# A change to a kernel

A Trainium2 kernel in Tile. Each change is traced through the code before it is run; then its result is given, and at the end why.

## The inputs

From the reference program:

~~~python
D_MODEL = 1024
BATCH = 1
SEQ = 1024
DEPTH = 1
GRID_W = 64
N_Q_HEADS = 16
N_KV_HEADS = 4
HEAD_DIM = 64
ROPE_THETA = 10000.0
Q_BLOCK = 128
SSD_EXPAND = 2
D_INNER = SSD_EXPAND * D_MODEL
SSD_HEAD_DIM = 64
N_SSD_HEADS = D_INNER // SSD_HEAD_DIM
N_SSD_GROUPS = 4
D_STATE = 128
D_CONV = 5
CHUNK = 128
D_FF = 4 * D_MODEL
EPS = 1e-6
ATTN_Q_DIM = N_Q_HEADS * HEAD_DIM
ATTN_KV_DIM = N_KV_HEADS * HEAD_DIM
CONV_DIM = D_INNER + 2 * N_SSD_GROUPS * D_STATE
D_IN_PROJ = ATTN_Q_DIM + 2 * ATTN_KV_DIM + CONV_DIM + D_INNER + 2 * N_SSD_HEADS + 2 * D_MODEL
kernel_name = "hybrid_gqa_ssd_griffin_merge_block"
_drawn_inputs = setup_inputs
def setup_inputs(seed: int = 0) -> dict:
    key = jax.random.key(seed)
    ks = jax.random.split(key, 20)
    f32 = jnp.float32
    L = DEPTH
    nrm = lambda k, shape, s: jax.random.normal(k, shape, f32) * s
    x = jax.random.normal(ks[0], (BATCH, SEQ, D_MODEL), f32)
    c = jax.random.normal(ks[1], (BATCH, D_MODEL), f32)
    w_ada = nrm(ks[2], (L, D_MODEL, 6 * D_MODEL), 0.5 * D_MODEL ** -0.5)
    b_ada = nrm(ks[3], (L, 6 * D_MODEL), 0.02)
    norm1_w = 1.0 + nrm(ks[4], (L, D_MODEL), 0.02)
    norm2_w = 1.0 + nrm(ks[5], (L, D_MODEL), 0.02)
    w_in = nrm(ks[6], (L, D_MODEL, D_IN_PROJ), D_MODEL ** -0.5)
    q_norm_w = 1.0 + nrm(ks[7], (L, HEAD_DIM), 0.02)
    k_norm_w = 1.0 + nrm(ks[8], (L, HEAD_DIM), 0.02)
    conv_w = nrm(ks[9], (L, D_CONV, CONV_DIM), D_CONV ** -0.5)
    conv_b = nrm(ks[10], (L, CONV_DIM), 0.02)
    A_log = jnp.log(jax.random.uniform(ks[11], (L, 2, N_SSD_HEADS), f32, 1.0, 16.0))
    dt0 = jnp.exp(jax.random.uniform(ks[12], (L, 2, N_SSD_HEADS), f32, np.log(1e-3), np.log(1e-1)))
    dt_bias = dt0 + jnp.log(-jnp.expm1(-dt0))
    ssd_D = 1.0 + nrm(ks[13], (L, N_SSD_HEADS), 0.02)
    ssd_norm_w = 1.0 + nrm(ks[14], (L, D_INNER), 0.02)
    w_attn_out = nrm(ks[15], (L, ATTN_Q_DIM, D_MODEL), ATTN_Q_DIM ** -0.5)
    w_ssd_out = nrm(ks[16], (L, D_INNER, D_MODEL), D_INNER ** -0.5)
    w_o = nrm(ks[17], (L, D_MODEL, D_MODEL), D_MODEL ** -0.5)
    w_mlp1 = nrm(ks[18], (L, D_MODEL, D_FF), D_MODEL ** -0.5)
    w_mlp2 = nrm(ks[19], (L, D_FF, D_MODEL), D_FF ** -0.5)
    return {"x": x, "c": c, "w_ada": w_ada, "b_ada": b_ada, "norm1_w": norm1_w, "norm2_w": norm2_w,
            "w_in": w_in, "q_norm_w": q_norm_w, "k_norm_w": k_norm_w, "conv_w": conv_w, "conv_b": conv_b,
            "A_log": A_log, "dt_bias": dt_bias, "ssd_D": ssd_D, "ssd_norm_w": ssd_norm_w,
            "w_attn_out": w_attn_out, "w_ssd_out": w_ssd_out, "w_o": w_o,
            "w_mlp1": w_mlp1, "w_mlp2": w_mlp2}
def setup_inputs(seed=0):
    import zlib
    import numpy as np
    out = dict(_drawn_inputs(seed))
    spreads = {}
    factors = {'norm1_w': 8.0,
     'norm2_w': 6.209,
     'q_norm_w': 8.0,
     'k_norm_w': 8.0,
     'conv_b': 27.682,
     'ssd_D': 64.0,
     'ssd_norm_w': 30.634}
    for name, (base, spread) in spreads.items():
        noise = np.random.default_rng([zlib.crc32(name.encode()), seed]).standard_normal(out[name].shape)
        drawn = base * np.exp(spread * noise) if base else spread * noise
        out[name] = __import__('jax').numpy.asarray(drawn.astype(out[name].dtype))
    for name, factor in factors.items():
        out[name] = (out[name] * factor).astype(out[name].dtype)
    return out
~~~

## The kernel

This version passes the check below. Parts that the changes do not touch are left out, as marked.

~~~python
from contextlib import ExitStack
import numpy as np
import concourse.bass as bass
import concourse.tile as tile
from concourse import mybir
from concourse._compat import with_exitstack
F32 = mybir.dt.float32
F32R = mybir.dt.float32r
BF16 = mybir.dt.bfloat16
AF = mybir.ActivationFunctionType
ALU = mybir.AluOpType
AX = mybir.AxisListType
PSUM = bass.MemoryType.PSUM
DRAM = bass.MemoryType.DRAM
P = 128
S = 1024
D = 1024
NT = S // P
KT = D // P
NH = 16
NKV = 4
HD = 64
DI = 2048
NSH = 32
NG = 4
DFF = 4096
EPS = 1e-6
OFF_K, OFF_V, OFF_X, OFF_B, OFF_C = 1024, 1280, 1536, 3584, 4096
OFF_Z, OFF_DT, OFF_G = 4608, 6656, 6720
QKV_N = 400
GATES_EARLY = 12
LEAD2 = 0
ZEARLY = 2
DT0, DTS = 12, 5
MSTEP = 2
L2 = 2
L0 = 18
HELD = 2
LOG = (1, 3)
# ... lines 40 to 45 stand in the diff
CACC = 3
PADS = 4
YC = 1.7
PSX = 4
SC0, SC1 = 26, 3.5
GATES = 16 - 2 * len(GPOS)
M3 = {mybir.EngineType.PE}
M2 = {mybir.EngineType.PE}
LEAD3 = 400
BIG = 1.5 * 2.0 ** 15
BAR = 1e30
def weave(tc, *streams, lead=0):
    st = [[g, float(total), 0.0, i] for i, (g, total) in enumerate(streams)]
    while st:
        for s in sorted(st, key=lambda e: e[2] / e[1]):
            try:
                if s[3] == 0 and lead:
                    with tc.high_priority(offset=lead):
                        cost = next(s[0])
                else:
                    cost = next(s[0])
            except StopIteration:
                st.remove(s)
                break
            if cost is not None:
                s[2] += cost
                break
# ... lines 73 to 78 left out
def block(ctx: ExitStack, tc: tile.TileContext, ia, out, upto=99, dbg=None):
    nc = tc.nc
    V, A, G, T = nc.vector, nc.scalar, nc.gpsimd, nc.tensor
    dma = nc.sync.dma_start
    adma = nc.scalar.dma_start
    x_in = ia["x"][0]
    w_ada, w_in = ia["w_ada"][0], ia["w_in"][0]
    w_ao, w_so, w_o = ia["w_attn_out"][0], ia["w_ssd_out"][0], ia["w_o"][0]
    w1, w2 = ia["w_mlp1"][0], ia["w_mlp2"][0]
    b_ada = ia["b_ada"][0]
    dp = ctx.enter_context(tc.tile_pool(name="dram", bufs=1, space=DRAM))
    def dram(name, shape):
        return dp.tile(shape, F32, name=name, tag=name)
    q1_d = [dram(f"q1_{h}", [P, S]) for h in range(NH)]
    k1_d = [dram(f"k1_{g}", [P, S]) for g in range(NKV)]
    k2_d = [dram(f"k2_{g}", [P, S]) for g in range(NKV)]
    v1_d = [dram(f"v1_{g}", [P, NT, P]) for g in range(NKV)]
# ... lines 96 to 107 left out
    g_d = [dram(f"g_{i}", [D]) for i in range(2)]
    r_d = [[dram(f"r_{p}_{b}", [P, 512]) for b in range(8)] for p in range(DFF // P // 2)]
    h12_d = [[dram(f"h12_{q}_{j}", [P, 512]) for j in range(KT // 2)] for q in range(2)]
    x1_d = [dram(f"x1_{t}", [P, D]) for t in range(NT)]
    cp = ctx.enter_context(tc.tile_pool(name="const", bufs=1))
    masks = cp.tile([P, 5, P], F32, name="masks")
    dma(masks[:, 0], ia["masks"][:, 0])
    ident, GT, LT, LE, GE = (masks[:, i, :] for i in range(5))
# ... lines 116 to 118 left out
    vecT = cp.tile([P, 104], F32, name="vecT")
    CB0, N1, N2, SN, BA = 0, 24, 32, 40, 56
    sc = cp.tile([P, 8], F32, name="sc")
    modc = cp.tile([P, 4, 8], F32, name="modc")
    s1 = cp.tile([P, 8], F32, name="s1")
# ... lines 124 to 129 left out
    def bc(ap, shape):
        return ap.to_broadcast(shape)
    def tt(e, o, a, b, op):
        e.tensor_tensor(out=o, in0=a, in1=b, op=op)
    def rstd(pool, y, ss, n, k, e=V):
        v = pool.tile([P, 64], F32, name="rs_v", tag="rs_v", bufs=2)[:, :k]
        t = pool.tile([P, 64], F32, name="rs_t", tag="rs_t", bufs=2)[:, :k]
        e.tensor_scalar(out=v, in0=ss, scalar1=1.0 / n, scalar2=EPS, op0=ALU.mult, op1=ALU.add)
        A.activation(y, v, AF.Abs_reciprocal_sqrt)
        tt(e, t, v, y, ALU.mult)
        tt(e, t, t, y, ALU.mult)
        e.tensor_scalar(out=t, in0=t, scalar1=-0.5, scalar2=1.5, op0=ALU.mult, op1=ALU.add)
        tt(e, y, y, t, ALU.mult)
    def split(hi, lo, src, e_hi=None, e_lo=None):
        (e_hi or A.copy)(hi, src)
        tt(e_lo or V, lo, src, hi.bitcast(F32), ALU.subtract)
# ... lines 146 to 149 left out
    def load_w(src, shape=(KT, P), e_lo=None):
        raw = wp.tile([P, *shape], F32, name="wraw", tag="wraw")
        dma(raw, src)
        hi = wp.tile([P, *shape], F32R, name="whi", tag="whi")
        lo = wp.tile([P, *shape], F32R, name="wlo", tag="wlo")
        split(hi, lo, raw, e_lo=e_lo)
        return hi, lo
    def w_cols(w, c0, k0=0):
        return w[k0 * P:(k0 + KT) * P, c0:c0 + P].rearrange("(k p) c -> p k c", p=P)
    def gemm_cm(ps_pool, tag, wsrcs, ahi, alo, evac, bufs=None, pair=False, then=None, e_lo=None):
# ... lines 160 to 166 left out
        for i, half in order:
            if half == 0 and i + 1 < n and i + 1 not in ws:
                ws[i + 1] = load_w(wsrcs[i + 1], e_lo=e_lo)
            hi, lo = ws[i]
            if 1:
                ps = ps_pool.tile([P, 512], F32, name=tag, tag=tag, bufs=bufs)
                for k in range(KT):
                    T.matmul(ps, hi[:, k], ahi[k][half], start=k == 0, stop=False)
                    T.matmul(ps, hi[:, k], alo[k][half], start=False, stop=False)
                    T.matmul(ps, lo[:, k], ahi[k][half], start=False, stop=k == KT - 1)
                    yield 0.65
                evac(i, half, ps)
    def mod_acc(pool, sl, bufs=3, mb=2):
        acc = pool.tile([P, D], F32, name="macc", tag="macc", bufs=mb)
        for k in range(KT):
            wt = pool.tile([P, D], F32, name="wada", tag="wada", bufs=bufs)
            dma(wt, w_ada[k * P:(k + 1) * P, sl * D:(sl + 1) * D])
            if k == 0:
                V.tensor_scalar(out=acc, in0=wt, scalar1=sc[:, 0:1], scalar2=None, op0=ALU.mult)
            else:
                V.scalar_tensor_tensor(out=acc, in0=wt, scalar=sc[:, k:k + 1], in1=acc, op0=ALU.mult, op1=ALU.add)
            yield 1
        return acc
    def mod_col(acc, sl, mi, ps):
        for j in range(8):
            T.matmul(ps[:, j:j + 1], acc[:, j * P:(j + 1) * P], ones[:, 0:1], start=True, stop=True)
        tt(V, modc[:, mi], ps[:, 0:8], vecT[:, BA + sl * 8:BA + sl * 8 + 8], ALU.add)
    def scale_col(dst, mi, n0):
        V.scalar_tensor_tensor(out=dst, in0=modc[:, mi], scalar=1.0, in1=vecT[:, n0:n0 + 8], op0=ALU.add, op1=ALU.mult)
    hhi, hlo = act_tiles("h", KT)
    tws = ExitStack()
    twp = tws.enter_context(tc.tile_pool(name="tw", bufs=1, side="right", reuse_waits="tile"))
    def load_tw(n, srcs, e_lo=None):
        raw = twp.tile([P, 2, 512], F32, name="traw", tag="traw", bufs=2)
        c0 = 0
        for src in srcs:
            w = src.shape[1]
            dma(raw[:, :, c0:c0 + w], src.rearrange("(k p) c -> p k c", p=P))
            c0 += w
        hi = twp.tile([P, 2, 512], F32R, name="twh", tag="twh", bufs=5)
        lo = twp.tile([P, 2, 512], F32R, name="twl", tag="twl", bufs=5)
        split(hi[:, :, :n], lo[:, :, :n], raw[:, :, :n], e_lo=e_lo)
        return hi, lo
    def qkv_loads(g, e_lo=None):
        return [lambda kh=kh: load_tw(QKV_N, [w_in[kh * 256:(kh + 1) * 256, o:o + n] for o, n in (
            (256 * g, 256), (OFF_K + 64 * g, 64), (OFF_V + 64 * g, 64), (OFF_DT + 16 * g, 16))], e_lo) for kh in range(4)]
    psqs = ExitStack()
# ... lines 214 to 322 stand in the diff
                T.matmul(o, hlo[k][half][:, sl], hi[:, k % 2, :n], start=False, stop=k == KT - 1)
                if k % 2:
                    yield 6 * n / 2400.0
            evac(t, o)
        return nxt
    def z_loads(g):
        return [lambda kh=kh: load_tw(512, [w_in[kh * 256:(kh + 1) * 256, OFF_Z + g * 512:OFF_Z + (g + 1) * 512]])
                for kh in range(4)]
    def z_evac(g):
        def evac(t, ps):
            zs = twp.tile([P, 512], F32, name="zst", tag="zst", bufs=2)
            A.activation(zs, ps, AF.Silu)
            adma(z_d[g][:, t], zs)
        return evac
    def mod_stream(pool, psum, part):
        for sl, mi, gt in ((3, 2, None), (4, 3, None), (2, None, g_d[0]), (5, None, g_d[1]))[2 * part:2 * part + 2]:
            acc = yield from mod_acc(pool, sl, bufs=2, mb=1)
            if gt is None:
                mod_col(acc, sl, mi, psum())
            else:
                row = pool.tile([1, D], F32, name="grow", tag="wada", bufs=2)
                dma(row, b_ada[sl * D:(sl + 1) * D].unsqueeze(0))
                for hf in range(2):
                    ns = slice(hf * 512, (hf + 1) * 512)
                    ps = psum()
                    T.matmul(ps[0:1], ones[:, 0:1], acc[:, ns], start=True, stop=True)
                    tt(V, row[:, ns], ps[0:1], row[:, ns], ALU.add)
                dma(gt.unsqueeze(0), row)
            yield 1
        if part == 0:
            scale_col(s2, 3, N2)
    with tc.tile_pool(name="p1", bufs=1, reuse_waits="tile") as p1, \
            tc.tile_pool(name="ps1", bufs=1, space=PSUM, reuse_waits="tile") as ps1:
        with tc.manual_schedule(engines={mybir.EngineType.SP}):
            rope = p1.tile([P, NT, 2, HD], F32, name="rope", tag="sq", bufs=1)
            dma(rope, ia["rope"].rearrange("(t p) a d -> p t a d", p=P))
            qkw = p1.tile([P, 2, HD], F32, name="qkw")
            dma(qkw[:, 0], ia["q_norm_w"][0].partition_broadcast(P))
            dma(qkw[:, 1], ia["k_norm_w"][0].partition_broadcast(P))
# ... lines 362 to 364 left out
            dma(dtb, ia["dt_bias"][0].rearrange("a h -> (a h)").partition_broadcast(P))
            dma(nA, ia["A_log"][0].rearrange("a h -> (a h)").partition_broadcast(P))
# ... lines 367 to 370 left out
        V.tensor_copy(identr, ident)
        tabs = []
        for i in range(2):
            tb = p1.tile([P, NT, 2, HD], F32, name=f"tab{i}")
            for a in range(2):
                tt(G, tb[:, :, a], rope[:, :, a], bc(qkw[:, i].unsqueeze(1), [P, NT, HD]), ALU.mult)
            tabs.append(tb)
        dtraw = p1.tile([P, NT, 64], F32, name="dtraw")
        def qkv_post(g, half, raw):
# ... lines 380 to 382 left out
            ss = p1.tile([P, 20], F32, name="qss", tag="qss", bufs=2)
            V.tensor_reduce(out=ss, in_=sq.rearrange("p t h d -> p (t h) d"), axis=AX.X, op=ALU.add)
            rs = p1.tile([P, 20], F32, name="qrs", tag="qrs", bufs=2)
            rstd(p1, rs, ss, HD, 20)
            qn = p1.tile([P, 4, 5, HD], F32, name="qn", tag="qn", bufs=1)
            tt(V, qn, raw[:, :, 0:320].rearrange("p t (h d) -> p t h d", h=5),
               bc(rs.rearrange("p (t h) -> p t h", t=4).unsqueeze(3), [P, 4, 5, HD]), ALU.mult)
            t1 = p1.tile([P, 4, 5, HD], F32, name="t1", tag="t1", bufs=1)
            for i, h0, h1 in ((0, 0, 4), (1, 4, 5)):
# ... lines 392 to 394 left out
                tt(G, qn[:, :, h0:h1], qn[:, :, h0:h1], bc(tab[:, :, 1].unsqueeze(2), [P, 4, n, HD]), ALU.mult)
# ... lines 396 to 405 left out
            def transposes(j):
                hs = slice(half * 512, (half + 1) * 512)
# ... lines 408 to 411 left out
                A.copy(st, ps.bitcast(F32))
                if j < 4:
                    adma(q1_d[4 * g + j][:, hs], st)
                else:
                    adma(k1_d[g][0:HD, hs], st[0:HD])
                    adma(k1_d[g][HD:P, hs], st[0:HD])
                    adma(k2_d[g][0:HD, hs], st[HD:P])
                    adma(k2_d[g][HD:P, hs], st[HD:P])
            return [lambda j=j: transposes(j) for j in range(5)]
        todo = []
        def run_todo(after):
            if todo and todo[0][0] <= after:
                todo.pop(0)[1]()
        clock = [0]
        def pump(gen):
            while True:
                try:
                    next(gen)
                except StopIteration as e:
                    return e.value
                clock[0] += 1
                run_todo(clock[0])
        for g in range(NKV):
            raws = {}
            def evac(t, ps):
                half = t // 4
                if t % 4 == 0:
                    raws[half] = p1.tile([P, 4, QKV_N], F32, name="qkvr", tag="qkvr", bufs=2)
                A.copy(raws[half][:, t % 4], ps)
                if t % 4 == 3:
# ... lines 442 to 448 stand in the diff
            z2 = p1.tile([P, NT, 64], F32, name="dz2", tag="qkvr", bufs=2)
            pp = p1.tile([P, NT, 64], F32, name="dpp", tag="t1", bufs=1)
            tt(V, u, dtraw, bc(dtb.unsqueeze(1), [P, NT, 64]), ALU.add)
            A.activation(z, u, AF.Abs)
            A.activation(z, z, AF.Exp, scale=-1.0)
            V.tensor_scalar(out=z2, in0=z, scalar1=2.0, scalar2=None, op0=ALU.add)
            V.reciprocal(z2, z2)
            tt(V, z, z, z2, ALU.mult)
            tt(V, z2, z, z, ALU.mult)
            V.tensor_scalar(out=pp, in0=z2, scalar1=1.0 / 15, scalar2=None, op0=ALU.mult)
            for n in (13, 11, 9, 7, 5, 3):
                V.scalar_tensor_tensor(out=pp, in0=pp, scalar=1.0 / n, in1=z2, op0=ALU.add, op1=ALU.mult)
            V.scalar_tensor_tensor(out=pp, in0=pp, scalar=1.0, in1=z, op0=ALU.add, op1=ALU.mult)
            V.tensor_scalar(out=u, in0=u, scalar1=0.0, scalar2=None, op0=ALU.max)
            V.scalar_tensor_tensor(out=dt, in0=pp, scalar=2.0, in1=u, op0=ALU.mult, op1=ALU.add)
            V.tensor_scalar(out=z, in0=dt, scalar1=1e-37, scalar2=None, op0=ALU.max)
            A.activation(u, z, AF.Ln)
            A.activation(pp, u, AF.Exp, scale=-1.0)
            tt(V, pp, pp, z, ALU.mult)
            V.scalar_tensor_tensor(out=u, in0=pp, scalar=-1.0, in1=u, op0=ALU.add, op1=ALU.add)
            A.activation(nA, nA, AF.Exp)
            V.tensor_scalar(out=nA, in0=nA, scalar1=-1.0, scalar2=None, op0=ALU.mult)
            a = p1.tile([P, NT, 64], F32, name="da", tag="qkvr", bufs=2)
            tt(V, a, dt, bc(nA.unsqueeze(1), [P, NT, 64]), ALU.mult)
            yield
            a2 = p1.tile([P, 2, NT, 64], F32, name="a2", tag="qs", bufs=2)
            V.tensor_scalar(out=a2[:, 0], in0=a, scalar1=BIG, scalar2=None, op0=ALU.add)
            V.tensor_scalar(out=a2[:, 0], in0=a2[:, 0], scalar1=-BIG, scalar2=None, op0=ALU.add)
            tt(V, a2[:, 1], a, a2[:, 0], ALU.subtract)
            for nm, m, h0 in (("ef", LE, 0), ("sf", GT, 0), ("cf", ones, 0), ("eb", GE, 32), ("sb", LT, 32), ("cb", ones, 32)):
                if nm in ("ef", "eb"):
                    d = int(nm == "eb")
                    cs = p1.tile([P, 2, 2, 256], F32R, name="cs", tag="t1", bufs=1)
                    for b in range(2):
                        ps = ps1.tile([P, 512], F32, name="psd", tag="psd", bufs=2)
                        T.matmul(ps[:, :256], m, a2[:, b, :, h0:h0 + 32], start=True, stop=True)
                        src = ps[:, :256].rearrange("p (c g h) -> p h c g", c=NT, h=4)
                        hv, lv = (cs[:, b, q].rearrange("p (h c g) -> p h c g", h=4, c=NT) for q in range(2))
                        split(hv, lv, src)
                    yield
                    for q in range(4):
# ... lines 490 to 494 left out
                        A.copy(st[:, 0], pt[:, :256].rearrange("p (b l) -> p b l", b=2))
                        A.activation(st[:, 1], pt[:, :256].rearrange("p (b l) -> p b l", b=2), AF.Copy, scale=-1.0)
                        adma(cr_d[d][q].rearrange("(b p) l -> p b l", p=P), st[:, 0])
                        adma(cn_d[d][5 * q:5 * q + 4].rearrange("(b h) r l -> (h r) b l", h=2), st[:, 1])
# ... lines 499 to 502 left out
                    for q in range(2):
# ... lines 504 to 507 left out
                        A.copy(st[:, 0], pt.bitcast(F32)[:, :256].rearrange("p (b l) -> p b l", b=2))
                        adma(cn_d[d][20 + 4 * q:24 + 4 * q].rearrange("(b h) r l -> (h r) b l", h=2), st[:, 0])
# ... lines 510 to 512 left out
                A.activation(dec[nm], ps[:, :256].rearrange("p (c h) -> p c h", c=NT), AF.Exp)
# ... lines 514 to 517 left out
        for g in range(ZEARLY):
            zgen = gemm_tm(psq, "psq", 4, 512, None, z_evac(g), z_loads(g + 1) if g + 1 < NG else None, first)
            while True:
                try:
                    next(zgen)
                except StopIteration as e:
                    first = e.value
# ... lines 525 to 528 left out
                if n >= DT0 and (n - DT0) % DTS == 0:
                    next(dts, None)
                if n % MSTEP == 0:
                    next(mods, None)
        drain(dts)
        drain(mods)
        while todo:
            todo.pop(0)[1]()
    if upto <= 1:
        return dict(dt=dt, dec=dec, q1_d=q1_d, k1_d=k1_d, k2_d=k2_d, v1_d=v1_d)
    wp = ctx.enter_context(tc.tile_pool(name="wp", bufs=2, reuse_waits="tile"))
    HK = KT // 2
# ... lines 541 to 546 left out
    def w1_op(src, e_hi=None, e_lo=None):
        hi, lo = op_slot()
        split(hi, lo, src, e_hi, e_lo)
        return hi, lo
    def z_run(g, w, todo, step):
        zgen = gemm_tm(psq, "psq", 4, 512, None, z_evac(g), z_loads(g + 1) if g + 1 < NG else None, w)
        n = 0
        while True:
            try:
                next(zgen)
            except StopIteration as e:
                return e.value
            n += 1
            if n % step == 0:
                next(todo, None)
    with tc.tile_pool(name="p1m", bufs=1, reuse_waits="tile") as p1m, tc.tile_pool(name="ps1m", bufs=1, space=PSUM) as ps1m:
        mods = mod_stream(p1m, lambda: ps1m.tile([P, 512], F32, name="psm", tag="psm", bufs=2), 1)
        def spaced():
            for n in range(99):
                yield
                next(mods, None)
                yield
        with tc.manual_schedule(engines={mybir.EngineType.PE}):
            first = z_run(2, first, spaced(), 1)
# ... lines 571 to 573 left out
    H11, H12, H21, H22 = ([(hhi[k + j][h], hlo[k + j][h]) for j in range(HK)] for k, h in ((0, 0), (0, 1), (HK, 0), (HK, 1)))
    U2, U3, U4 = ([tuple(stp.tile([P, 512], F32R, name=f"{n}{q}_{j}") for q in "hl") for j in range(HK)]
                  for n in ("u2", "u3", "u4"))
    with tc.tile_pool(name="p1b", bufs=1, reuse_waits="tile") as p1b:
        def diff(t, a, b):
            u = p1b.tile([P, 512], F32, name="df", tag="df", bufs=3)
            tt(G, t, a[0].bitcast(F32), b[0].bitcast(F32), ALU.subtract)
            tt(G, u, a[1].bitcast(F32), b[1].bitcast(F32), ALU.subtract)
            tt(G, t, t, u, ALU.add)
        def sums():
            for j in range(HK):
# ... lines 585 to 588 left out
                for q in range(2):
                    tt(G, t, t, H11[j][q].bitcast(F32), ALU.add)
                split(*U2[j], t)
                yield
                for q in range(2):
                    tt(G, t, t, H21[j][q].bitcast(F32), ALU.subtract)
# ... lines 595 to 597 left out
        z_run(3, first, todo, 2)
# ... lines 599 to 604 left out
    with tc.tile_pool(name="p2", bufs=1, reuse_waits="tile") as p2, \
# ... lines 606 to 608 left out
        def conv(i, pad):
            acc = accs.pop() if accs else acc_tile()
            A.activation(acc, pad[:, 0:S], AF.Identity, scale=cwT[:, i:i + 1], bias=vecT[:, CB0 + i:CB0 + i + 1])
            for k in range(1, 5):
                V.scalar_tensor_tensor(out=acc, in0=pad[:, k:k + S], scalar=cwT[:, 24 * k + i:24 * k + i + 1],
                                       in1=acc, op0=ALU.mult, op1=ALU.add)
            A.activation(acc, acc, AF.Silu)
            if i >= 20:
                adma(bc_d[i - 20][:, 1], acc)
                return
            if i >= 16:
                adma(bc_d[i - 16][:, 0], acc)
            late.append(lambda: to_tokens(i, acc))
        late = []
        def to_tokens(i, y):
            st = p2.tile([P, NT, P], F32, name="cst", tag="cst", bufs=2)
            for hf in range(2):
                pt = ps2.tile([P, 512], F32, name="pst", tag="pst", bufs=2)
                for c in range(4):
                    T.transpose(pt[:, c * P:(c + 1) * P], y[:, (hf * 4 + c) * P:(hf * 4 + c + 1) * P], ident)
                A.copy(st[:, hf * 4:hf * 4 + 4], pt.rearrange("p (c n) -> p c n", c=4))
            if i >= 16:
                adma(xb_d[i - 16][:, :, 512:640], st)
            else:
                adma(xb_d[i // 4][:, :, (i % 4) * P:(i % 4 + 1) * P], st)
# ... lines 634 to 637 left out
        def load_pair(p):
            cs = slice(pairs[p][2], pairs[p][2] + 2 * P)
            rs = []
            for h in range(2):
                t = p2_tile("r1", [P, HK, 2, P], 1) if h and p else wp.tile([P, HK, 2, P], F32, name="r0", tag="wraw")
                dma(t, w_in[h * HK * P:(h + 1) * HK * P, cs].rearrange("(k p) (a c) -> p k a c", p=P, c=P))
                rs.append(t)
            return rs
        def done(kind, i, pad):
            if kind == "conv":
                conv(i, pad)
            else:
                adma(gt_d[i], pad[:, 2:S + 2])
        def w_sum(a, b, op):
            t = p2_tile("ws", [P, HK, P], 4)
            tt(G, t, a, b, op)
# ... lines 654 to 661 left out
        def pad_tile():
            t = p2.tile([P, S + 4], F32, name="pad", tag="pad", bufs=PADS)
            G.memset(t[:, 0:2], 0.0)
            G.memset(t[:, S + 2:S + 4], 0.0)
            return t
        H0, H1 = slice(2, 514), slice(514, 1026)
# ... lines 668 to 674 left out
        def p2_tile(tag, shape, bufs):
            return pre[tag].pop() if pre[tag] else p2.tile(shape, F32, name=tag, tag=tag, bufs=bufs)
        def first_sum():
            for j in range(HK):
                tu = tus.pop() if tus else p2.tile([P, 2, 512], F32, name="u1", tag="cst", bufs=2)
                t, u = tu[:, 0], tu[:, 1]
                tt(V, t, H12[j][0].bitcast(F32), H11[j][0].bitcast(F32), ALU.subtract)
                tt(V, u, H12[j][1].bitcast(F32), H11[j][1].bitcast(F32), ALU.subtract)
                tt(V, t, t, u, ALU.add)
                split(*H12[j], t)
        for p, (kind, i0, _) in enumerate(pairs):
            r0, r1 = nxt
            a11, a21, a12, a22 = r0[:, :, 0], r0[:, :, 1], r1[:, :, 0], r1[:, :, 1]
            pa, pb = pad_tile(), pad_tile()
            def fifth():
                t = p2_tile("p5", [P, 512], 1)
                A.copy(t, product(w1_op(sm1, e_lo=G), H12))
# ... lines 692 to 699 left out
            A.copy(c1, product(w1_op(a11), H11))
            sm2 = w_sum(sm1, a11, ALU.subtract)
            tt(V, pa[:, H0], c1, product(w1_op(a12), H21), ALU.add)
            tt(V, pa[:, H1], c1, product(w1_op(sm2, e_lo=G), U2), ALU.add)
            if p == 0:
                first_sum()
            sm3 = w_sum(a11, a21, ALU.subtract)
            tt(V, pb[:, H1], pa[:, H1], product(w1_op(sm3, e_lo=G), U3), ALU.add)
            if late:
                late.pop(0)()
            tt(V, pb[:, H0], pb[:, H1], product(w1_op(a22), U4), ALU.subtract)
# ... lines 711 to 713 left out
            tt(G, pb[:, H1], pb[:, H1], p5, ALU.add)
            tt(G, pa[:, H1], pa[:, H1], p5, ALU.add)
            if late:
                late.pop(0)()
            sm4 = w_sum(a12, sm2, ALU.subtract)
            done(kind, i0 + 1, pb)
            tt(V, pa[:, H1], pa[:, H1], product(w1_op(sm4, e_lo=G), H22), ALU.add)
            done(kind, i0, pa)
        while late:
            late.pop(0)()
    sts.close()
    if upto <= 2:
        return dict( z_d=z_d, s2=s2, modc=modc)
    with tc.tile_pool(name="p3k", bufs=1, reuse_waits="tile") as p3k, \
            tc.tile_pool(name="p3", bufs=1, reuse_waits="tile") as p3, \
            tc.tile_pool(name="ps3", bufs=1, space=PSUM, reuse_waits="tile") as ps3:
        def gates_stream(pool, psp, i0, i1, bufs=2, e_lo=None):
            def evac(i, half, ps):
                st = pool.tile([P, 512], F32, name="ost", tag="ost", bufs=2)
                A.copy(st, ps)
                adma(gt_d[i0 + i][:, half * 512:(half + 1) * 512], st)
            yield from gemm_cm(psp, "psg", [w_cols(w_in, OFF_G + i * P) for i in range(i0, i1)], hhi, hlo, evac, bufs=bufs, e_lo=e_lo)
        def attn_stream():
            kv, qs = {}, {}
            def load_head(h):
                g = h // 4
                if h % 4 == 0:
                    k1, k2, v1 = (p3k.tile(shp, F32R, name=nm, tag=nm, bufs=2)
                                  for nm, shp in (("k1", [P, S]), ("k2", [P, S]), ("v1", [P, NT, P])))
# ... lines 743 to 751 left out
            def scores(u):
# ... lines 753 to 756 left out
                ts = slice(t * P, (t + 1) * P)
# ... lines 758 to 761 left out
                nm = p3.tile([P, 1], F32, name="nm", tag="nm", bufs=4)
                V.tensor_reduce(out=nm, in_=ps, axis=AX.X, op=ALU.max, negate=True)
                pfs[u] = p3.tile([P, S], F32, name="pf", tag="pf", bufs=2)
                A.activation(pfs[u], ps, AF.Exp, bias=nm, accum_out=zall[:, u:u + 1])
            def turn(u, hf):
# ... lines 767 to 772 left out
                for k in range(4):
                    T.transpose(pt[:, k], pf[:, (hf * 4 + k) * P:(hf * 4 + k + 1) * P], ident)
                js = slice(j * P, (j + 1) * P)
                split(phs[b, hf][:, :, js], pls[b, hf][:, :, js], pt)
            pvs, rzs, avs = {}, {}, {}
            def sums(h):
# ... lines 779 to 781 left out
                T.transpose(pz[0:NT, 0], zi, ident)
                zr = p3.tile([NT, P], F32, name="zr", tag="zr", bufs=1)
                A.copy(zr, pz[0:NT, 0])
                adma(rz_d[h].rearrange("(t p) -> t p", p=P), zr)
# ... lines 786 to 788 left out
            def divide(b):
                h, av, hs = b // 2, avs.pop(b), slice((b % 2) * 512, (b % 2 + 1) * 512)
                tt(G, av, av, rzs[h][:, hs], ALU.mult)
                dma(av_d[h // 2][(h % 2) * HD:(h % 2 + 1) * HD, hs], av)
            def values(b, hf):
# ... lines 794 to 797 left out
                pv, ph, pl = pvs[b], phs.pop((b, hf)), pls.pop((b, hf))
# ... lines 799 to 807 left out
                if hf == 1:
                    ax = p3.tile([HD, 512], F32, name="ax", tag="ax", bufs=1)
                    A.copy(ax, pv[HD:])
# ... lines 811 to 826 left out
            for u in range(NU + 4):
# ... lines 828 to 832 left out
                for hf in range(2):
# ... lines 834 to 836 left out
                    if hf == 0:
                        c = next(pvq, None)
# ... lines 839 to 850 left out
        with tc.manual_schedule(engines=M2):
            weave(tc, (attn_stream(), 128 * 2.72 + L0), (gates_stream(p3, ps3, 0, GATES_EARLY, 1, G), GATES_EARLY * 10.4), lead=LEAD2)
    if upto <= 3:
        return dict(gt_d=gt_d, av_d=av_d, rz_d=rz_d)
    def out_stream(ps_pool, tag, wsrcs, hi, lo, dst, pool, then, bufs=2):
        def evac(i, half, ps):
            st = pool.tile([P, 512], F32, name="ost", tag="ost", bufs=2)
            A.copy(st, ps)
            adma(dst[i][:, half * 512:(half + 1) * 512], st)
        yield from gemm_cm(ps_pool, tag, wsrcs, hi, lo, evac, bufs=bufs, pair=True, then=then)
    def load_g(pool, k0, hi, lo):
        for half in range(2):
            for k in range(KT):
                t = k0 + k
                w = vecT[:, SN + t:SN + t + 1]
                r = pool.tile([P, 512], F32, name="graw", tag="araw", bufs=3)
                dma(r, y_d[t // 4][:, t % 4, half * 512:(half + 1) * 512])
                A.activation(hi[k][half], r, AF.Copy, scale=w)
                V.scalar_tensor_tensor(out=lo[k][half], in0=r, scalar=w, in1=hi[k][half].bitcast(F32), op0=ALU.mult, op1=ALU.subtract)
    with tc.tile_pool(name="p4", bufs=1, reuse_waits="tile") as p4, \
# ... lines 871 to 873 left out
        pick = wp.tile([P, KT, P], F32, name="pick", tag="wraw")[0:28].rearrange("p (h a) l -> p h a l", h=4)
        dma(pick[0:20], ia["pick"])
        for q in range(2):
            dma(pick[20 + 4 * q:24 + 4 * q], ia["pick"][0:4])
        identr = p4.tile([P, P], F32R, name="identr")
        V.tensor_copy(identr, ident)
# ... lines 880 to 882 left out
        for i in range(2):
            for d in range(2):
                G.memset(cst[i][d].bitcast(F32), 0.0)
                G.memset(cmv[i][d].bitcast(F32), 0.0)
                V.tensor_copy(cmv[i][d][0:28], pick)
        Dbc = p4.tile([P, NSH], F32, name="Dbc")
        dma(Dbc, ia["ssd_D"][0].partition_broadcast(P))
        cnt = [0]
        def bwd_stream(g):
            hs = slice(8 * g, 8 * g + 8)
            prev = None
            for c in range(7, 0, -1):
# ... lines 895 to 898 left out
                tt(G, xd, xt, bc(dec["sb"][:, c, hs].unsqueeze(2), [P, 8, HD]), ALU.mult)
# ... lines 900 to 911 left out
        def scan_load(g, c):
            hs = slice(8 * g, 8 * g + 8)
# ... lines 914 to 922 left out
            r0 = c * 8 + 2 * g
            for d in range(2):
                dma(e["st"][d][0:28].bitcast(F32), cn_d[d][:, r0:r0 + 2])
                dma(e["mv"][d][4:20:5].bitcast(F32), cr_d[d].rearrange("q (h r) l -> q h r l", h=4)[:, :, r0:r0 + 2])
# ... lines 927 to 935 left out
            A.copy(e["cb"], ps[:, :P])
            if c < 7:
                e["xd"] = p4.tile([P, 8, HD], F32, name="xdf", tag="xd", bufs=3)
                tt(G, e["xd"], e["xt"], bc(dec["sf"][:, c, hs].unsqueeze(2), [P, 8, HD]), ALU.mult)
# ... lines 940 to 942 left out
        def scan_w(e, hh):
            ex = []
            for d in range(2):
# ... lines 946 to 948 left out
                ex.append(p4.tile([P, 4, P], F32, name="e", tag="e", bufs=3))
                A.activation(ex[d].rearrange("p h l -> p (h l)"), pd, AF.Exp)
            wh = p4.tile([P, 4, P], F32, name="w", tag="w", bufs=4)
            e["w"].append(wh)
            tt(V, wh, ex[0], ex[1], ALU.add)
            tt(V, wh, wh, bc(e["cb"].unsqueeze(1), [P, 4, P]), ALU.mult)
        def scan_off(e, prev, ed):
            c, hs = e["c"], e["hs"]
            if "u" not in e:
                e["u"] = p4.tile([P, 8, HD], F32, name="u", tag="u", bufs=2)
                tt(G, e["u"], e["xt"], bc(Dbc[:, hs].unsqueeze(2), [P, 8, HD]), ALU.mult)
# ... lines 960 to 965 left out
            tt(G, e["u"], e["u"], t, ALU.add)
# ... lines 967 to 980 left out
        def scan_y(e):
# ... lines 982 to 987 left out
            tt(G, e["u"], e["u"], e["sz"], ALU.mult)
            junk = p4.tile([P, 512], F32, name="sqj", tag="yo", bufs=2)
            A.activation(junk, e["u"], AF.Square, accum_out=ssq[:, c, g:g + 1])
        def scan_out(e):
            pt = ps4.tile([P, 512], F32, name="psm", tag="psx", bufs=PSX)
            for j in range(4):
                T.transpose(pt[:, j * P:(j + 1) * P], e["u"][:, j * P:(j + 1) * P], ident)
            gt = p4.tile([P, 4, P], F32, name="gts", tag="gts", bufs=2)
            A.copy(gt.rearrange("p j l -> p (j l)"), pt)
            adma(y_d[e["g"]][:, :, e["c"] * P:(e["c"] + 1) * P], gt)
        ahi, alo = act_tiles("a", KT)
        def load_a():
            for half in range(2):
                ns = slice(half * 512, (half + 1) * 512)
                for k in range(KT):
# ... lines 1003 to 1005 left out
        ghi, glo = act_tiles("g", KT)
        pipe = {"done": 0}
        def scan():
# ... lines 1009 to 1012 left out
            for g in range(NG):
                bw = bwd_stream(g + 1) if g + 1 < NG else iter(())
                for c in range(NT + (2 if g == NG - 1 else 0)):
# ... lines 1016 to 1039 left out
                    if next(bw, None):
                        yield 0.85
                    o, p = p, e
        def products():
            yield from gates_stream(p4, ps4, GATES_EARLY, GATES)
            yield from out_stream(ps4, "psg", [w_cols(w_ao, i * P) for i in range(KT)], ahi, alo, a_d, p4, load_a)
            while pipe["done"] < 16:
                yield None
            yield from out_stream(ps4, "psg", [w_cols(w_so, i * P) for i in range(KT - HELD)], ghi, glo, s_d, p4,
                                  lambda: load_g(p4, 0, ghi, glo))
        with tc.manual_schedule(engines=M3):
# ... lines 1051 to 1056 left out
    def half_tiles(pool, tag, name):
        t = [[[pool.tile([P, 512], F32R, name=f"{name}{p}_{k}_{h}", tag=tag, bufs=32) for p in ("h", "l")]
              for k in range(KT)] for h in range(2)]
        return [[[t[h][k][p] for h in range(2)] for k in range(KT)] for p in range(2)]
    def mrg_tiles(name):
        return [[[mp.tile([P, 512], F32R, name=f"{name}{p}_{k}_{h}", tag="mrg", bufs=32)
                  for h in range(2)] for k in range(KT)] for p in ("h", "l")]
# ... lines 1064 to 1066 left out
    def load_wo():
        raw = wop.tile([P, D], F32, name="woraw", tag="woraw", bufs=4)
        k = len(wo_raw)
        dma(raw, w_o[k * P:(k + 1) * P, :])
        wo_raw.append(raw)
    g2hi, g2lo = mrg_tiles("g2")
    with tc.tile_pool(name="p5", bufs=1, reuse_waits="tile") as p5, \
# ... lines 1074 to 1076 left out
        order = list(range(KT - HELD, KT)) + list(range(KT - HELD))
# ... lines 1078 to 1081 left out
        def norm_rows():
            for hf in range(2):
                ps = ps5.tile([P, 512], F32, name="psr", tag="psr", bufs=2)
                for c in range(4):
                    dg = p5.tile([P, P], F32, name="dg", tag="dg", bufs=2)
                    V.tensor_scalar(out=dg, in0=ident, scalar1=rs8[:, hf * 4 + c:hf * 4 + c + 1], scalar2=None, op0=ALU.mult)
                    T.matmul(ps[:, c * P:(c + 1) * P], ones, dg, start=True, stop=True)
                A.copy(rbc[:, hf * 512:(hf + 1) * 512], ps)
        def merge(i, half, ps):
            hs = slice(half * 512, (half + 1) * 512)
            ld = []
            for nm, src in (("e_a", a_d[i]), ("e_ga", gt_d[i]), ("e_gs", gt_d[8 + i]), ("e_s", s_d[i])):
                if nm == "e_s" and i in part:
                    break
                t = p5.tile([P, 512], F32, name=nm, tag=nm, bufs=2)
                dma(t, src[:, hs])
                ld.append(t)
# ... lines 1099 to 1101 left out
            tt(G, a, a, ga, ALU.mult)
            tt(G, gs, gs, rbc[:, hs], ALU.mult)
# ... lines 1104 to 1110 left out
        nxt = load_w(w_cols(w_so, jobs[0][0] * P, jobs[0][1] * KT))
        for n, (i, second) in enumerate(jobs):
            hi, lo = nxt
            if n + 1 < len(jobs):
                nxt = load_w(w_cols(w_so, jobs[n + 1][0] * P, jobs[n + 1][1] * KT))
            if n == 1:
                load_g(p5, KT, g2hi, g2lo)
                V.tensor_reduce(out=st8, in_=ssq, axis=AX.X, op=ALU.add)
                rstd(p5, rs8, st8, DI, 8)
# ... lines 1120 to 1124 left out
            for half in range(2):
                ps = part[i][half] if i in part else ps5.tile([P, 512], F32, name="psg", tag="psg", bufs=6)
                for k in range(KT):
                    T.matmul(ps, hi[:, k], ahi[k][half], start=k == 0 and (i not in part or not second), stop=False)
                    T.matmul(ps, hi[:, k], alo[k][half], start=False, stop=False)
                    T.matmul(ps, lo[:, k], ahi[k][half], start=False, stop=bool(second) and k == KT - 1)
# ... lines 1131 to 1141 left out
        ps = ps7.tile([P, 512], F32, name="pp", tag=tag, bufs=4)
# ... lines 1143 to 1156 left out
    with tc.tile_pool(name="p6", bufs=1, reuse_waits="tile") as p6:
# ... lines 1158 to 1165 left out
        def turned(hf, k):
            ps = ps7.tile([P, 512], F32, name="pst", tag="ps1", bufs=4)
            for j in range(4):
                T.transpose(ps[:, j * P:(j + 1) * P], x1[hf * 4 + j][:, k * P:(k + 1) * P], ident)
            return ps
        def modulated(f, ps, k):
            A.activation(f, ps, AF.Identity, scale=s2[:, k:k + 1], bias=modc[:, 2, k:k + 1])
        for t in range(NT):
            th, sl = t // 4, slice((t % 4) * P, (t % 4 + 1) * P)
# ... lines 1175 to 1205 left out
        hp = hps.enter_context(tc.tile_pool(name="hp", bufs=1, side="right", reuse_waits="tile"))
# ... lines 1207 to 1212 left out
        for j in range(HK):
            fa, fb = tmp("fa"), tmp("fb")
# ... lines 1215 to 1230 left out
    with tc.tile_pool(name="p7", bufs=1, reuse_waits="tile") as p7:
# ... lines 1232 to 1259 left out
        def load_raw(p):
            cs = slice(2 * p * P, (2 * p + 2) * P)
            r0 = wp.tile([P, HK, 2, P], F32, name="r0", tag="wraw")
# ... lines 1263 to 1270 left out
        NR = NP // KR
        B11_, B12_, SY, B21_, B22_ = range(5)
        src = {B11_: (0, 0), B12_: (0, 1), B21_: (1, 0), B22_: (1, 1)}
# ... lines 1274 to 1300 left out
                        slots[nm][k] = act_tile("sl")
# ... lines 1302 to 1364 left out
        for p in range(NP):
            if p + 1 < NP:
                raws[p + 1] = load_raw(p + 1)
            r0, r1 = raws.pop(p)
# ... lines 1369 to 1381 left out
                    slots[f] = [act_tile("sl") for k in range(KR)]
# ... lines 1383 to 1420 left out
        slots[b] = [act_tile("sl") for k in range(KR)]
# ... lines 1422 to 1425 left out
    with tc.tile_pool(name="p8", bufs=1, reuse_waits="tile") as p8:
        acc = {}
        for i, p in enumerate(ORDER):
            for t in range(4):
                acc[p, t] = p8.tile([P, 512], F32, name="ac", tag="ac", bufs=4) if i == 6 else hp.tile([P, 512], F32, name="ac", tag="ops", bufs=24)
# ... lines 1431 to 1434 left out
        def mm(ps, t, a, b, start, stop):
            sl = slice(t * P, (t + 1) * P)
# ... lines 1437 to 1485 left out
        first = (NR - 1) % 2
# ... lines 1487 to 1528 left out
def kernel(**inputs):
# ... lines 1530 to 1532 left out
    arrays, ia = {}, {}
    for name, a in {**{n: np.ascontiguousarray(inputs[n]) for n in _INS}, **constants()}.items():
        arrays[f"in_{name}_dram"] = a
        ia[name] = nc.dram_tensor(f"in_{name}_dram", a.shape, mybir.dt.from_np(a.dtype), kind="ExternalInput").ap()
# ... lines 1537 to 1541 left out
~~~

## The check

Each version is built for the chip and then run in the instruction-level simulator with its race detector on. The run must end, and the outputs must be finite and agree with the reference within bounds. A version can fail by a data race, a semaphore race, a deadlock, NaN or inf, wrong values, a read of memory that it has not written, or a refusal by the build. The simulator fills memory that was never written with NaN and refuses most reads of bytes that still belong to an earlier tile. Tile gives a tile its slot at its first write; tiles of one tag take their slots in the order in which the code first writes them, while other ready work may be reordered; a deadlock over slots is found when the kernel is built.

## Change 1, to the kernel above

~~~diff
--- before.py
+++ after.py
@@ -40,6 +40,7 @@
 NPRE = 5
 GPOS = (13,)
 KR = 4
+XK = 3
 RING = 16
 LA = 3
 LA0 = 2
@@ -214,109 +215,120 @@
     psq = psqs.enter_context(tc.tile_pool(name="psq", bufs=1, space=PSUM, side="right", reuse_waits="tile"))
     with tc.tile_pool(name="p0", bufs=1) as p0, tc.tile_pool(name="ps0", bufs=1, space=PSUM) as ps0:
         rows = p0.tile([120, P], F32, name="rows1")
-        rows2 = p0.tile([104, P], F32, name="rows2")
         crow = p0.tile([8, P], F32, name="crow")
         dma(crow, ia["c"][0].rearrange("(t p) -> t p", p=P))
+        vrows = []
+        for r0, nm in ((BA, "b_ada"), (N1, "norm1_w"), (CB0, "conv_b"), (N2, "norm2_w"), (SN, "ssd_norm_w")):
+            src = ia[nm][0].rearrange("(t p) -> t p", p=P)
+            vr = p0.tile([src.shape[0], P], F32, name=f"rows_{nm}")
+            adma(vr, src)
+            vrows.append((r0, vr))
         ps = ps0.tile([P, 512], F32, name="psv", tag="psv", bufs=2)
         T.transpose(ps[:, :8], crow, ident[:8, :8])
         A.activation(sc, ps[:, :8], AF.Silu)
-        def load_rows():
-            for r0, nm in ((BA, "b_ada"), (N1, "norm1_w"), (CB0, "conv_b"), (N2, "norm2_w"), (SN, "ssd_norm_w")):
-                src = ia[nm][0].rearrange("(t p) -> t p", p=P)
-                dma(rows2[r0:r0 + src.shape[0], :], src)
+        def vectors():
             ps = ps0.tile([P, 512], F32, name="psv", tag="psv", bufs=2)
-            T.transpose(ps[:, :104], rows2, ident[:104, :104])
+            for r0, vr in vrows:
+                n = vr.shape[0]
+                T.transpose(ps[:, r0:r0 + n], vr, ident[:n, :n])
             V.tensor_copy(vecT, ps[:, :104])
-        xs, xT = {}, {}
+        xs, ada, w0 = {}, {}, []
         ss = p0.tile([P, 8], F32, name="ss")
         rs = p0.tile([P, 8], F32, name="rs")
         def x_load(t):
-            xs[t] = p0.tile([P, D], F32, name="xs", tag="xs", bufs=4)
+            xs[t] = p0.tile([P, D], F32, name="xs", tag="xs", bufs=8)
             dma(xs[t], x_in[t * P:(t + 1) * P, :])
             junk = p0.tile([P, D], BF16, name="junk", tag="junk", bufs=1)
             A.activation(junk, xs[t], AF.Square, accum_out=ss[:, t:t + 1])
         def x_unit(half):
             h4 = slice(half * 4, half * 4 + 4)
-            rstd(p0, rs[:, h4], ss[:, h4], D, 4, G)
+            rstd(p0, rs[:, h4], ss[:, h4], D, 4)
             for t in range(half * 4, half * 4 + 4):
-                if half and t % 2:
+                if t % 2:
                     V.tensor_scalar(out=xs[t], in0=xs[t], scalar1=rs[:, t:t + 1], scalar2=None, op0=ALU.mult)
                 else:
                     A.activation(xs[t], xs[t], AF.Copy, scale=rs[:, t:t + 1])
-        def x_turn(half, k):
+        def x_mod(half, k):
             ps = ps0.tile([P, 512], F32, name="pst", tag="pst", bufs=2)
             for t in range(4):
                 T.transpose(ps[:, t * P:(t + 1) * P], xs[half * 4 + t][:, k * P:(k + 1) * P], ident)
-            return ps
-        def x_mod(half, turned):
+            hi, lo = hhi[k][half], hlo[k][half]
+            A.activation(hi, ps, AF.Identity, scale=s1[:, k:k + 1], bias=modc[:, 0, k:k + 1])
+            f = p0.tile([P, 512], F32, name="xf", tag="xf", bufs=4)
+            V.tensor_scalar(out=f, in0=ps, scalar1=s1[:, k:k + 1], scalar2=modc[:, 0, k:k + 1], op0=ALU.mult, op1=ALU.add)
+            late.append((G if half and k % 4 in LOG else V, lo, f, hi.bitcast(F32), ALU.subtract))
+            while len(late) > 1:
+                tt(*late.pop(0))
+        def ada_load(k):
+            ada[k] = p0.tile([P, 2, KT, P], F32, name="wada", tag="wada", bufs=3)
+            for j in range(2):
+                dma(ada[k][:, j], w_ada[:, j * D + k * P:j * D + (k + 1) * P].rearrange("(r p) c -> p r c", p=P))
+        def ada_mod(k):
+            w = ada.pop(k)
+            ps = ps0.tile([P, 512], F32, name="psv", tag="psv", bufs=2)
+            for j in range(2):
+                for r in range(KT):
+                    T.matmul(ps[:, j:j + 1], w[:, j, r], sc[:, r:r + 1], start=r == 0, stop=r == KT - 1)
+            tt(V, modc[:, 0:2, k], ps[:, 0:2], vecT[:, BA + k:BA + k + 9:8], ALU.add)
+            V.scalar_tensor_tensor(out=s1[:, k:k + 1], in0=modc[:, 1, k:k + 1], scalar=1.0, in1=vecT[:, N1 + k:N1 + k + 1],
+                                   op0=ALU.add, op1=ALU.mult)
+        def first_gemm(k):
+            hi, lo = w0[k // 2]
+            for t in range(4):
+                o, sl = first_ps[t][:, :QKV_N], slice(t * P, (t + 1) * P)
+                T.matmul(o, hhi[k][0][:, sl], hi[:, k % 2, :QKV_N], start=k == 0, stop=False)
+                T.matmul(o, hhi[k][0][:, sl], lo[:, k % 2, :QKV_N], start=False, stop=False)
+                T.matmul(o, hlo[k][0][:, sl], hi[:, k % 2, :QKV_N], start=False, stop=k == KT - 1)
+        late = []
+        first_ps = [psq.tile([P, 512], F32, name="psq", tag="psq", bufs=4) for t in range(4)]
+        with tc.manual_schedule(engines={mybir.EngineType.SP, mybir.EngineType.DVE}):
+            loads = qkv_loads(0, G)
+            for t in range(4):
+                x_load(t)
+            ada_load(0)
+            vectors()
+            w0.append(loads[0]())
+            x_unit(0)
+            ada_load(1)
+            ada_load(2)
+            w0.append(loads[1]())
             for k in range(KT):
-                src = turned(k)
-                hi, lo = hhi[k][half], hlo[k][half]
-                A.activation(hi, src, AF.Identity, scale=s1[:, k:k + 1], bias=modc[:, 0, k:k + 1])
-                if k % 2 == 0:
-                    fb = p0.tile([P, D], F32, name="xf", tag="macc", bufs=2)
-                f = fb[:, (k % 2) * 512:(k % 2 + 1) * 512]
-                V.tensor_scalar(out=f, in0=src, scalar1=s1[:, k:k + 1], scalar2=modc[:, 0, k:k + 1], op0=ALU.mult, op1=ALU.add)
-                late.append((G if k % 4 in LOG else V, lo, f, hi.bitcast(F32), ALU.subtract))
-                while len(late) > 1:
-                    tt(*late.pop(0))
+                if k + 3 < KT:
+                    if k == XK:
+                        for t in range(4, 8):
+                            x_load(t)
+                    ada_load(k + 3)
+                    if (k + 3) % 2 == 0:
+                        w0.append(loads[(k + 3) // 2]())
+                ada_mod(k)
+                x_mod(0, k)
+                if k:
+                    first_gemm(k - 1)
+                if k == KT - 2:
+                    x_unit(1)
             tt(*late.pop(0))
-        late = []
-        def mod1(sl, between=None):
-            g = mod_acc(p0, sl, bufs=7)
-            n = 0
-            try:
-                while True:
-                    next(g)
-                    n += 1
-                    if between:
-                        between(n)
-            except StopIteration as e:
-                return e.value
-        def mod2(acc, mi, sl):
-            ps = ps0.tile([P, 512], F32, name="psv", tag="psv", bufs=2)
-            mod_col(acc, sl, mi, ps)
-        with tc.manual_schedule(engines={mybir.EngineType.SP, mybir.EngineType.DVE}):
-            def first_half(n):
-                if n <= 4:
-                    x_load(n - 1)
-                if n == 4:
-                    x_unit(0)
-                    for k in range(KT):
-                        xT[k] = p0.tile([P, 512], F32, name="xT", tag="xT", bufs=8)
-                        A.copy(xT[k], x_turn(0, k))
-                if n == 6:
-                    load_rows()
-            scale = mod1(1, first_half)
-            shift = mod1(0)
-            mod2(scale, 1, 1)
-            scale_col(s1, 1, N1)
-            mod2(shift, 0, 0)
-            loads = qkv_loads(0, G)
-            first = [f() for f in loads[:2]]
-            for t in range(4, 8):
-                x_load(t)
-            first += [f() for f in loads[2:]]
-            x_mod(0, lambda k: xT[k])
+            first_gemm(KT - 1)
             dma(masks[:, 1:5], ia["masks"][:, 1:5])
             dma(rows, ia["conv_w"][0].rearrange("k (t p) -> (k t) p", p=P))
-            x_unit(1)
-            x_mod(1, lambda k: x_turn(1, k))
+            for k in range(KT):
+                x_mod(1, k)
+            tt(*late.pop(0))
+            first = w0
         ps = ps0.tile([P, 512], F32, name="psv", tag="psv", bufs=2)
         T.transpose(ps[:, :120], rows, ident[:120, :120])
         V.tensor_copy(cwT, ps[:, :120])
     if upto <= 0:
         return dict(hhi=hhi, hlo=hlo, s1=s1)
-    def gemm_tm(psp, tag, bufs, n, loads, evac, nxt_loads, first=None):
+    def gemm_tm(psp, tag, bufs, n, loads, evac, nxt_loads, first=None, made=()):
         w = first or [f() for f in loads]
         nxt = []
         for t in range(NT):
             if t >= 4 and nxt_loads:
                 nxt.append(nxt_loads[t - 4]())
             half, sl = t // 4, slice((t % 4) * P, (t % 4 + 1) * P)
-            ps = psp.tile([P, 512], F32, name=tag, tag=tag, bufs=bufs)
+            ps = made[t] if t < len(made) else psp.tile([P, 512], F32, name=tag, tag=tag, bufs=bufs)
             o = ps[:, :n]
-            for k in range(KT):
+            for k in range(KT if t >= len(made) else 0):
                 hi, lo = w[k // 2]
                 T.matmul(o, hhi[k][half][:, sl], hi[:, k % 2, :n], start=k == 0, stop=False)
                 T.matmul(o, hhi[k][half][:, sl], lo[:, k % 2, :n], start=False, stop=False)
@@ -442,7 +454,7 @@
                     for j, f in enumerate(qkv_post(g, half, raws[half])):
                         todo.append((clock[0] + 21 + 2 * j, f))
             first = pump(gemm_tm(psq, "psq", 4, QKV_N, qkv_loads(g), evac,
-                                 qkv_loads(g + 1) if g + 1 < NKV else z_loads(0), first))
+                                 qkv_loads(g + 1) if g + 1 < NKV else z_loads(0), first, () if g else first_ps))
         def dt_stream():
             u = p1.tile([P, NT, 64], F32, name="du", tag="sq", bufs=1)
             z = p1.tile([P, NT, 64], F32, name="dz", tag="qn", bufs=1)
~~~

### Trace

1. The hunks in order.
   - Constants: `XK = 3` is added.
   - p0 inputs: `rows2` goes. Five `rows_*` tiles are loaded by `adma` and transposed piecewise into one `psv` bank by `vectors()`.
   - x path: `xs` goes from 4 to 8 bufs, `rstd` moves to V, `xT` and `x_turn` go, and `xf` gets its own tag with 4 bufs.
   - Modulation: `mod1`/`mod2` are replaced by `ada_load` (tag `wada`, [P,2,8,128], 3 bufs) and `ada_mod` (TensorE into `psv`).
   - First product: `first_gemm` fills four `psq` tiles `first_ps` for tokens 0..511 inside p0.
   - `gemm_tm` gets `made`, and the g=0 call passes `first_ps`.

2. Vector rows. The lengths are conv_b 3072/128=24 at 0, norm1_w 8 at 24, norm2_w 8 at 32, ssd_norm_w 16 at 40 and b_ada 48 at 56. The ranges 0-24, 24-32, 32-40, 40-56 and 56-104 cover exactly what `V.tensor_copy(vecT, ps[:, :104])` reads. Could the five tiles share one buffer, since `vr` is one variable in a `bufs=1` pool? The kernel's `tb = p1.tile(..., name=f"tab{i}")` keeps both tables live in a `bufs=1` pool, so an explicit name makes its own tag. Each transpose starts at partition 0, so all of them use row group 0, and no two are distinct row tiles running side by side in the bank. A transpose clears bits, not data, so the earlier columns stay.

3. Modulation values. `ada[k][:, j]` holds `w_ada[(r p), j*D + k*P + c]` as [p, r, c]. The matmul takes `w[:, j, r]` as stationary [128,128] and `sc[:, r:r+1]` as moving, so output row c sums over p and r. That is the 1024-term product for column k*P+c. The old code used sl=1 with mi=1 and sl=0 with mi=0, so j serves as both. Bias slice `BA + k:BA + k + 9:8` gives 56 and 64 for k=0, and 63 and 71 for k=7, matching `BA+sl*8+k`. Both sides of the add are [P,2], with one PSUM input. `s1` is (modc[1]+1)*norm1, as `scale_col` did for one column.

4. Written bits in `ada_mod`. j=0 runs r=0..7 to its end before j=1 issues `start` in the same bank. The second start clears bits of column 0 but leaves its data (the Trainium skill, PSUM page), and no later matmul adds to column 0. Column 1 accumulates on its own bits. Closed.

5. `first_gemm` groups. Four groups are open together from k=0 to 7. Does one start wipe another? Each `first_ps[t]` is a [P,512] fp32 tile, a whole 2 KiB bank, and there are four with `bufs=4`. `psv` and `pst` use other banks: 2+2+4=8 banks. Each group gets start once at k==0 and stop at k==7.

6. Does `first_gemm` read `hlo` before it is written? In trip k, `x_mod(0,k)` appends lo(k) and pops until one remains, thus issuing lo(k-1); then `first_gemm(k-1)` reads it.
   - k=0 issues no gemm.
   - k=1: lo(0) is issued, then gemm(0).
   - k=7: lo(6) is issued, then gemm(6).
   - After the loop `tt(*late.pop(0))` issues lo(7), then `first_gemm(KT - 1)`.

   In the half-1 loop the queue starts empty, and its final pop issues the last one. Closed.

7. Does `w0[k // 2]` exist in time? Two entries exist before the loop. k=1 appends loads[2] (k+3=4) and k=3 appends loads[3] (k+3=6). gemm(4) is called at k=5 and gemm(6) at k=7, both after. Four of the five `twh` slots are held. `traw` has 2: loads[2] waits only on the ACT copy and GpSimd subtraction of loads[0], neither of which needs SP.

8. SP order against `wada` slots. `ada_load(k + 3)` stands before `ada_mod(k)`, yet it takes the slot of ada[k] (3 bufs). Is that a cycle? SP is held in order, so at k=0 SP stops at ada_load(3) until the matmuls of ada_mod(0) finish. Those need ada[0] (already issued), `sc` (from `crow`, loaded earlier) and a `psv` slot. The `psv` slot is freed by the silu that made `sc`. Nothing in that chain lies behind ada_load(3) on SP.
   - Middle trip, k=3: SP has x_load(4..7) into fresh `xs` slots, then ada_load(6) waiting on ada_mod(3), then loads[3]. ada_mod(3) needs ada[3] and the `psv` slot of ada_mod(1), freed by its DVE add.
   - Last load, k=4: ada_load(7) waits on ada_mod(4), needing ada[4], issued at k=1.

   TensorE is not in the manual set and the slot wait concerns only the DMA, so no cycle appears.

9. DVE order. The sequence is vecT copy (rows via the ACT queue), rstd(0), odd x scaling, then per k: modc add, s1, f, lo(k-1). `x_unit(1)` at k=6 needs the Squares of xs[4..7], whose DMAs went out at k=3 on SP. The SP stops before them are ada_load(3), (4), (5), waiting on ada_mod(0), (1), (2), all ahead on DVE. The loads for k=7 do not depend on x_unit(1). f(k) takes the `xf` slot of f(k-4), whose reader was issued by trip k-3. This closes, including the GpSimd readers in half 1.

10. x tiles. All eight `xs` are resident; `x_load(t)` squares before `x_unit` scales in place on the same tile, so the ordering is a tracked hazard. Columns 0-3 and 4-7 of `ss` are filled before their own `rstd`. The default `e=V` is an ordinary SBUF use.

11. Space in p0, bytes per partition. Before: 1536 + 16384 (xs) + 2048 + 28672 (wada) + 8192 (macc) + 16384 (xT) = 73216. After: 512+512+2560 + 32768 + 2048 + 24576 + 8192 = 71168. The small statistic tiles are equal. It shrinks.

12. `gemm_tm` with `made`. For t=0..3, `range(0)` skips the matmuls and `evac(t, o)` copies `made[t][:, :400]`, complete after step 6. t=4 opens a fifth `psq` tile, which waits for the copy of first_ps[0] on ACT, an engine outside the manual set in p0. Calls with `made=()` keep `range(KT)`. The first 400 columns are the ones written, and QKV_N=400=256+64+64+16.

13. Clock shift. Group 0 now yields 16 times instead of 32. Half 0 posts at clock 0 (transposes due 21..29), half 1 at 16 (37..45), g=1 half 0 at 32, g=1 half 1 at 48. The two-deep tag `qs` is reused at 32 after 21..29 have been popped, and at 48 after 37..45. Previously the posts were at 16, 32, 48, with the same spacing. The z loop's clock lines are left out; every due time is relative to `clock[0]`, so only an absolute count there could disagree.

14. Removed names: `rows2`, `xT`, `mod1`, `mod2` have no printed reader. `mod_acc`, `mod_col` and `scale_col` remain for `mod_stream`. `masks[:, 1:5]` is still loaded before p1, and the new p0 code uses only `ident`.

15. Weighing. No certain fault was met. The riskiest new access is the `wada` reload placed before the reader that frees its slot; it closes because ada_mod(k) needs only `ada[k]`, issued three loads earlier. Next is `first_gemm` reading `hlo[k-1]`, closed by `while len(late) > 1: tt(*late.pop(0))`. Remaining doubt lies in unseen scheduler behaviour and the left-out z loop. The forecast is that the version passes.

Verdict before the run: it passes the check (chance of passing: 84 in 100).

### Result

The version passed the check.

## Why change 1 passed

A near version read memory that it had not written, or went out of bounds:

~~~text
RuntimeError: Attempt to read data for sbuf tensor hl_0_0_363 (id: 38) accessed memory that's uninitialized
~~~

From that version to this one:

~~~diff
--- before.py
+++ after.py
@@ -273,4 +273,11 @@
             V.scalar_tensor_tensor(out=s1[:, k:k + 1], in0=modc[:, 1, k:k + 1], scalar=1.0, in1=vecT[:, N1 + k:N1 + k + 1],
                                    op0=ALU.add, op1=ALU.mult)
+        def first_gemm(k):
+            hi, lo = w0[k // 2]
+            for t in range(4):
+                o, sl = first_ps[t][:, :QKV_N], slice(t * P, (t + 1) * P)
+                T.matmul(o, hhi[k][0][:, sl], hi[:, k % 2, :QKV_N], start=k == 0, stop=False)
+                T.matmul(o, hhi[k][0][:, sl], lo[:, k % 2, :QKV_N], start=False, stop=False)
+                T.matmul(o, hlo[k][0][:, sl], hi[:, k % 2, :QKV_N], start=False, stop=k == KT - 1)
         late = []
         first_ps = [psq.tile([P, 512], F32, name="psq", tag="psq", bufs=4) for t in range(4)]
@@ -296,12 +303,10 @@
                 ada_mod(k)
                 x_mod(0, k)
-                hi, lo = w0[k // 2]
-                for t in range(4):
-                    o, sl = first_ps[t][:, :QKV_N], slice(t * P, (t + 1) * P)
-                    T.matmul(o, hhi[k][0][:, sl], hi[:, k % 2, :QKV_N], start=k == 0, stop=False)
-                    T.matmul(o, hhi[k][0][:, sl], lo[:, k % 2, :QKV_N], start=False, stop=False)
-                    T.matmul(o, hlo[k][0][:, sl], hi[:, k % 2, :QKV_N], start=False, stop=k == KT - 1)
+                if k:
+                    first_gemm(k - 1)
                 if k == KT - 2:
                     x_unit(1)
+            tt(*late.pop(0))
+            first_gemm(KT - 1)
             dma(masks[:, 1:5], ia["masks"][:, 1:5])
             dma(rows, ia["conv_w"][0].rearrange("k (t p) -> (k t) p", p=P))
~~~

The place most easily broken is the deferred low half. `x_mod(0, k)` appends the subtraction that writes `hlo[k][0]` to `late`, and `while len(late) > 1:` leaves that newest entry unissued. After trip k, lo(k-1) has been issued and lo(k) has not.

The passing code therefore runs `first_gemm(k - 1)` under `if k:`, and closes with `tt(*late.pop(0))` before `first_gemm(KT - 1)`.

The near version had the matmuls inline with `hi, lo = w0[k // 2]` and `hlo[k][0][:, sl]` directly after `x_mod(0, k)`. In trip 0 the third matmul read `hlo[0][0]` while its only writer still sat in `late`. The message names `hl_0_0`, likely that very tile; the helper `act_tiles` that names it is left out.

The deciding rule comes from the code and the message: Tile tracks dependencies in the order the code issues instructions, so a read issued before the write has no producer to wait for, and the simulator refuses the NaN-filled bytes.

The four accumulations stay sound because each `psq` tile fills one bank, with one start at k=0 and one stop at k=7.

The trace in hindsight. The forecast was right. Step 6 decided it: it set each pop of `late` against each `first_gemm` call, including the final pop, which is exactly what separates the near version. Step 15 ranked the `wada` reload as riskier; the failure seen nearby was in the `hlo` read it placed second.

Step 2 has one false phrase, "all of them use row group 0": `b_ada` has 48 rows, which reach into the second 32-row group. Its conclusion does not suffer, since all five tiles start at partition 0. Step 9's list of SP stops before `x_load(4)` leaves out loads[2], issued at k=1, which waits for the `traw` slot of loads[0]; step 7 shows that this wait depends only on ACT and GpSimd work, so the order still closes.

The recounts hold: 73216 and 71168 bytes, 8 banks, 16 yields. Step 13 rested on left-out lines for the `qs` tiles in `qkv_post` and for the z loop's clock; the pass settles both doubts for the simulator. Nothing was run on a chip.

To carry over. When a new reader is moved into a loop whose writer is issued one trip late through a pending list, list which entry is still pending at the read, in the first trip and after the last, and check that the list is emptied before the final read.
